# Two-layer trunk of feed-forward, convolution, gated recurrence and forgetting attention

A Trainium2 kernel in Tile, and a series of changes to it. Each change is traced through the code, then its result is given.

The kernel keeps 512 tokens transposed in `xT` and runs two layers of feed-forward, mixer, feed-forward. `stream` loads weight rows by DMA, splits them into F32R `hi` and `lo` parts and accumulates three matmuls per product in PSUM banks taken by tag from `BANKS`. The norm is applied late: `xh` and `xl` hold x times gain, while `end_norm` makes `self.inv`, which scales results as they leave PSUM. The mixer runs two interleaved `hgrn` generators, forgetting attention over eight heads with a score lookahead, and a three-tap convolution. Tiles rotate through tagged slots, dependencies between engines are derived from the tile accesses, and added scheduling edges keep activations behind their table loads.

## The inputs

The reference program's inputs, by name, type and shape:

~~~text
x: float32 [1, 512, 1024]
ffn1_norm: float32 [2, 1024]
ffn1_w_in: float32 [2, 1024, 5632]
ffn1_w_out: float32 [2, 2816, 1024]
mix_norm: float32 [2, 1024]
w_mix_in: float32 [2, 1024, 3336]
conv_w: float32 [2, 3, 256]
hgrn_lb_logits: float32 [2, 256]
hgrn_out_gain: float32 [2, 64]
fox_q_gain: float32 [2, 64]
fox_k_gain: float32 [2, 64]
fox_f_bias: float32 [2, 8]
w_mix_out: float32 [2, 1024, 1024]
ffn2_norm: float32 [2, 1024]
ffn2_w_in: float32 [2, 1024, 5632]
ffn2_w_out: float32 [2, 2816, 1024]
~~~

## The kernel

This version passes the check below.

~~~python
from contextlib import ExitStack
import concourse.bass as bass
import concourse.tile as tile
from concourse import mybir
from concourse._compat import with_exitstack
from concourse.masks import make_identity
F32 = mybir.dt.float32
F32R = mybir.dt.float32r
BF16 = mybir.dt.bfloat16
U8 = mybir.dt.uint8
I32 = mybir.dt.int32
AF = mybir.ActivationFunctionType
ALU = mybir.AluOpType
AX = mybir.AxisListType
LNEXP = "natural_log_exp_and_others"
SILU = "silu_and_others"
NOSYNC = mybir.DependencyInfo(mybir.DependencyClass.NoSync, mybir.DependencyReason.DATA)
BANKS = {"mm": 3, "sc": 2, "pt": 2, "po": 1}
ACT_SCALES = (3,)
LOOK = 3
PREP = 0
P = 128
T = 512
D = 1024
DEPTH = 2
KD = D // P
FF = 2816
NFF = FF // P
EPS = 1e-6
CH = 64
NCH = T // CH
HD = 64
NH = 8
C_X, C_B, C_C, H_Q, H_F, H_I, H_G = (256 * i for i in range(7))
F_Q, F_K, F_V, F_F = 1792, 2304, 2816, 3328
class Trunk:
    def __init__(self, ctx, tc):
        self.tc = tc
        self.nc = tc.nc
        nc = self.nc
        self.const = ctx.enter_context(tc.tile_pool(name="const", bufs=1))
        self.res = ctx.enter_context(tc.tile_pool(name="res", bufs=1))
        self.wp = ctx.enter_context(tc.tile_pool(name="wp", bufs=1))
        self.ps = ctx.enter_context(
            tc.tile_pool(name="ps", bufs=1, space=bass.MemoryType.PSUM)
        )
        self.ident = self.const.tile([P, P], F32, tag="ident", name="ident")
        make_identity(nc, self.ident)
        self.ones_mean = self.const.tile([P, P], F32, tag="ones_mean", name="ones_mean")
        nc.vector.memset(self.ones_mean, 1.0 / D)
        self.epsc = self.const.tile([P, 1], F32, tag="epsc", name="epsc")
        nc.vector.memset(self.epsc, EPS)
        self.xT = self.res.tile([P, KD, T], F32, tag="xT", name="xT")
        self.xh = [
            self.res.tile([P, T], F32R, tag=f"xh{k}", name=f"xh{k}") for k in range(KD)
        ]
        self.xl = [
            self.res.tile([P, T], F32R, tag=f"xl{k}", name=f"xl{k}") for k in range(KD)
        ]
        self.uid = 0
        self.ntog = 0
        self.tab, self.tab_users = None, []
    def build_consts(self):
        nc = self.nc
        c = self.const
        self.ones_r = c.tile([1, P], F32, tag="ones_r", name="ones_r")
        nc.vector.memset(self.ones_r, 1.0)
        self.ones_blk = c.tile([P, P], F32, tag="ones_blk", name="ones_blk")
        nc.vector.memset(self.ones_blk, 0.0)
        for h in range(2):
            nc.vector.memset(self.ones_blk[64 * h : 64 * h + 64, 64 * h : 64 * h + 64], 1.0 / 64)
        self.smask = c.tile([P, T], F32, tag="smask", name="smask")
        nc.vector.memset(self.smask, 1.0)
        nc.vector.memset(self.smask.rearrange("p (c t) -> p c t", t=CH)[:, :, 0:1], 0.0)
        self.identb = c.tile([P, P], BF16, tag="identb", name="identb")
        nc.vector.tensor_copy(self.identb, self.ident)
        self.utri = c.tile([P, T], F32R, tag="utri", name="utri")
        self.maskb = c.tile([P, P], BF16, tag="maskb", name="maskb")
        self.lmask = c.tile([P, 6, P], U8, tag="lmask", name="lmask")
        with self.tc.tile_pool(name="ctmp", bufs=1) as tp:
            ft = tp.tile([P, P], I32, tag="ft", name="ft")
            pt = tp.tile([P, P], I32, tag="pt", name="pt")
            nc.gpsimd.iota(ft, pattern=[[1, P]], base=0, channel_multiplier=0)
            nc.gpsimd.iota(pt, pattern=[[0, P]], base=0, channel_multiplier=1)
            ftf = tp.tile([P, P], F32, tag="ftf", name="ftf")
            ptf = tp.tile([P, P], F32, tag="ptf", name="ptf")
            nc.vector.tensor_copy(ftf, ft)
            nc.vector.tensor_copy(ptf, pt)
            x = tp.tile([P, P], I32, tag="x", name="x")
            nc.vector.tensor_tensor(x, ft, pt, op=ALU.bitwise_xor)
            xf = tp.tile([P, P], F32, tag="xf", name="xf")
            nc.vector.tensor_copy(xf, x)
            later = tp.tile([P, P], F32, tag="later", name="later")
            nc.vector.tensor_tensor(later, ftf, ptf, op=ALU.is_gt)
            a = tp.tile([P, P], F32, tag="a", name="a")
            b = tp.tile([P, P], F32, tag="b", name="b")
            for l in range(1, 7):
                nc.vector.tensor_scalar(a, xf, scalar1=float(2 ** (l - 1)), scalar2=None, op0=ALU.is_ge)
                nc.vector.tensor_scalar(b, xf, scalar1=float(2**l), scalar2=None, op0=ALU.is_lt)
                nc.vector.tensor_mul(a, a, b)
                nc.vector.tensor_mul(self.lmask[:, l - 1, :], a, later)
            nc.vector.tensor_scalar(self.maskb, later, scalar1=-1e30, scalar2=None, op0=ALU.mult)
            nc.vector.tensor_tensor(self.utri[:, :P], ftf, ptf, op=ALU.is_ge)
            of = tp.tile([P, T - P], F32, tag="of", name="of")
            nc.vector.memset(of, 1.0)
            nc.vector.tensor_copy(self.utri[:, P:], of)
    def n(self, s):
        self.uid += 1
        return f"{s}_{self.uid}"
    def bank(self, tag):
        return self.ps.tile([P, T], F32, tag=tag, name=self.n(tag), bufs=BANKS[tag])
    def next4(self):
        self.ntog += 1
        return [self.bank(t) for t in (("mm", "mm", "mm", "po"), ("sc", "sc", "pt", "pt"))[self.ntog % 2]]
    def table(self, name):
        p = self.nc.scalar.preload_act_table_set(name)
        for user in self.tab_users:
            self.tc.add_manual_dep(p.ins, user, NOSYNC, reason="table order")
        self.tab_users = []
        self.tab = p.ins.name
    def act(self, out, in_, func, **kw):
        i = self.nc.scalar.activation(out, in_, func, **kw)
        if self.tab is not None:
            self.tc.add_manual_dep(i.ins, self.tab, NOSYNC, reason="table order")
        self.tab_users.append(i.ins.name)
    def granule(self, parts, kk):
        nc = self.nc
        st = self.wp.tile([P, 2, 520], F32, tag="st", name=self.n("st"), bufs=3)
        c = 0
        for ap in parts:
            w = ap.shape[1]
            nc.sync.dma_start(
                st[:, :kk, c : c + w], ap.rearrange("(k p) c -> p k c", p=P)
            )
            c += w
        res = []
        with self.tc.high_priority():
            step = kk if c * kk <= 528 else 1
            for j in range(0, kk, step):
                hi = self.wp.tile([P, 528], F32R, tag="hi", name=self.n("hi"), bufs=4)
                lo = self.wp.tile([P, 528], F32R, tag="lo", name=self.n("lo"), bufs=4)
                h3, l3 = (
                    a[:, : step * c].rearrange("p (k c) -> p k c", k=step) for a in (hi, lo)
                )
                nc.scalar.copy(h3, st[:, j : j + step, :c])
                nc.vector.tensor_sub(l3, st[:, j : j + step, :c], h3)
                res += [(h3[:, i, :], l3[:, i, :]) for i in range(step)]
        return res
    def mm3(self, acc, ah, al, bh, bl, first, last):
        nc = self.nc
        nc.tensor.matmul(acc, ah, bh, start=first, stop=False, skip_group_check=True)
        nc.tensor.matmul(acc, ah, bl, start=False, stop=False, skip_group_check=True)
        nc.tensor.matmul(acc, al, bh, start=False, stop=last, skip_group_check=True)
    def stream(self, jobs, parts_of, act, nk, mid=None):
        k = 0
        while k < nk:
            kk = min(2, nk - k)
            if mid is not None and k == 4:
                mid()
            rows = self.granule(parts_of(k, kk), kk)
            end = k + kk == nk
            order = (
                [(job, j) for job in jobs for j in range(kk)]
                if end
                else [(job, j) for j in range(kk) for job in jobs]
            )
            for (acc, cols, toks, *more), j in order:
                ah, al = act(k + j)
                hi, lo = rows[j]
                first, last = k + j == 0 and not more, end and j == kk - 1
                if toks is None:
                    self.mm3(acc, hi[:, cols], lo[:, cols], ah, al, first, last)
                else:
                    self.mm3(acc, ah[:, toks], al[:, toks], hi[:, cols], lo[:, cols], first, last)
            k += kk
    def xact(self, k):
        return self.xh[k], self.xl[k]
    def begin_norm(self, gain_ap):
        nc = self.nc
        self.gain = self.const.tile([P, KD], F32, tag="gain", name=self.n("gain"), bufs=2)
        nc.sync.dma_start(self.gain, gain_ap.rearrange("(k p) -> p k", p=P))
        self.sqacc = None
    def norm_part(self, j, pool):
        nc = self.nc
        xj = self.xT[:, j, :]
        nc.scalar.activation(self.xh[j], xj, AF.Copy, scale=self.gain[:, j : j + 1])
        nc.vector.scalar_tensor_tensor(
            out=self.xl[j], in0=xj, scalar=self.gain[:, j : j + 1], in1=self.xh[j],
            op0=ALU.mult, op1=ALU.subtract,
        )
        if j == 0:
            self.sqacc = self.res.tile([P, T], F32, tag="sqa", name=self.n("sqa"))
            nc.scalar.activation(self.sqacc, xj, AF.Square)
        else:
            sq = pool.tile([P, T], F32, tag="t", name=self.n("sq"), bufs=self.tb)
            nc.scalar.activation(sq, xj, AF.Square)
            nc.vector.tensor_add(self.sqacc, self.sqacc, sq)
    def rsqrt(self, out, v, r, t):
        nc = self.nc
        nc.scalar.activation(t, r, AF.Square)
        nc.vector.scalar_tensor_tensor(out=t, in0=v, scalar=EPS, in1=t, op0=ALU.add, op1=ALU.mult)
        nc.vector.tensor_scalar(t, t, scalar1=-0.5, scalar2=1.5, op0=ALU.mult, op1=ALU.add)
        nc.vector.tensor_mul(out, r, t)
    def end_norm(self, bank, pool):
        nc = self.nc
        nc.tensor.matmul(bank, self.ones_mean, self.sqacc, start=True, stop=True)
        r = pool.tile([P, T], F32, tag="t", name=self.n("nr"), bufs=self.tb)
        t = pool.tile([P, T], F32, tag="t", name=self.n("nt"), bufs=self.tb)
        self.table(LNEXP)
        self.act(r, bank, AF.Ln, bias=self.epsc)
        self.act(r, r, AF.Exp, scale=-0.5)
        self.inv = self.res.tile([P, T], F32, tag="inv", name=self.n("inv"))
        self.rsqrt(self.inv, bank, r, t)
    def ffn(self, w_in, w_out, next_gain):
        nc = self.nc
        tc = self.tc
        with tc.tile_pool(name=self.n("ffn"), bufs=1) as fp:
            self.tb = 3
            for half, (f0, nf) in enumerate(((0, 12), (12, NFF - 12))):
                gh, gl = {}, {}
                for f in range(f0, f0 + nf, 2):
                    banks = self.next4()
                    def parts(k, kk, f=f):
                        r = slice(k * P, (k + kk) * P)
                        return [
                            w_in[r, f * P : (f + 2) * P],
                            w_in[r, FF + f * P : FF + (f + 2) * P],
                        ]
                    self.stream(
                        [(bk, slice(c, c + P), None) for bk, c in zip(banks, (0, 256, 128, 384))],
                        parts, self.xact, KD,
                        (lambda: self.end_norm(self.bank("pt" if self.ntog % 2 == 0 else "mm"), fp))
                        if half == 0 and f == 0 else None,
                    )
                    if half == 0 and f == 0:
                        self.table(SILU)
                    for i in range(2):
                        pg, pu = banks[2 * i], banks[2 * i + 1]
                        gi = fp.tile([P, T], F32, tag="gi", name=self.n("gi"), bufs=2)
                        ui = fp.tile([P, T], F32, tag="ui", name=self.n("ui"), bufs=2)
                        nc.vector.tensor_mul(gi, pg, self.inv)
                        nc.vector.tensor_mul(ui, pu, self.inv)
                        self.act(gi, gi, AF.Silu)
                        nc.vector.tensor_mul(ui, gi, ui)
                        q = f + i - f0
                        gh[q] = fp.tile([P, T], F32R, tag=f"gh{q}", name=self.n("gh"))
                        gl[q] = fp.tile([P, T], F32R, tag=f"gl{q}", name=self.n("gl"))
                        nc.scalar.copy(gh[q], ui)
                        nc.vector.tensor_sub(gl[q], ui, gh[q])
                if half == 1 and next_gain is not None:
                    self.begin_norm(next_gain)
                for dg in range(2):
                    banks = self.next4()
                    def parts(k, kk, dg=dg):
                        r = slice((f0 + k) * P, (f0 + k + kk) * P)
                        return [w_out[r, dg * 512 : (dg + 1) * 512]]
                    self.stream(
                        [(bk, slice(c, c + P), None) for bk, c in zip(banks, (0, 128, 256, 384))],
                        parts, lambda k: (gh[k], gl[k]), nf,
                    )
                    for i in range(4):
                        j = dg * 4 + i
                        xj = self.xT[:, j, :]
                        nc.vector.scalar_tensor_tensor(
                            out=xj, in0=banks[i], scalar=0.5, in1=xj,
                            op0=ALU.mult, op1=ALU.add,
                        )
                        if half == 1 and next_gain is not None:
                            self.norm_part(j, fp)
    def lower_bounds(self, logits):
        nc = self.nc
        with self.tc.tile_pool(name="lbt", bufs=1) as tp:
            lg = tp.tile([P, DEPTH, 2], F32, tag="lg", name="lg")
            nc.sync.dma_start(lg, logits.rearrange("l (r p) -> p l r", p=P))
            m = tp.tile([P, 2], F32, tag="m", name="m")
            nc.vector.tensor_copy(m, lg[:, 0, :])
            for l in range(1, DEPTH):
                nc.vector.tensor_max(m, m, lg[:, l, :])
            e = tp.tile([P, DEPTH, 2], F32, tag="e", name="e")
            for l in range(DEPTH):
                nc.vector.tensor_sub(e[:, l, :], lg[:, l, :], m)
            self.act(e, e, AF.Exp)
            s = tp.tile([P, 2], F32, tag="s", name="s")
            nc.vector.tensor_copy(s, e[:, 0, :])
            for l in range(1, DEPTH):
                nc.vector.tensor_add(s, s, e[:, l, :])
            nc.vector.reciprocal(s, s)
            for l in range(DEPTH):
                nc.vector.tensor_mul(e[:, l, :], e[:, l, :], s)
            self.lb = self.const.tile([P, DEPTH, 2], F32, tag="lb", name="lb")
            self.lb1 = self.const.tile([P, DEPTH, 2], F32, tag="lb1", name="lb1")
            cum = tp.tile([P, 2], F32, tag="cum", name="cum")
            nc.vector.tensor_copy(cum, e[:, 0, :])
            for l in range(DEPTH):
                if l:
                    nc.vector.tensor_add(cum, cum, e[:, l, :])
                d = tp.tile([P, 2], F32, tag="d", name="d", bufs=2)
                nc.vector.tensor_sub(d, cum, e[:, 0, :])
                nc.vector.tensor_scalar(
                    self.lb[:, l, :], d, scalar1=0.0, scalar2=1.0, op0=ALU.max, op1=ALU.min
                )
                nc.vector.tensor_scalar(
                    self.lb1[:, l, :], self.lb[:, l, :], scalar1=-1.0, scalar2=1.0,
                    op0=ALU.mult, op1=ALU.add,
                )
            one = tp.tile([P, DEPTH, 2], F32, tag="one", name="one")
            nc.vector.tensor_scalar(
                one, self.lb1, scalar1=0.0, scalar2=-1e30, op0=ALU.is_equal, op1=ALU.mult
            )
            nc.vector.tensor_scalar(
                self.lb1, self.lb1, scalar1=2.0**-40, scalar2=None, op0=ALU.max
            )
            self.act(self.lb1, self.lb1, AF.Ln)
            nc.vector.tensor_add(self.lb1, self.lb1, one)
    def mix(self, l, w, w_out, conv_w, out_gain, q_gain, k_gain, f_bias, next_gain):
        nc, tc = self.nc, self.tc
        FM2 = [slice(0, P), slice(P, 2 * P)]
        TOK = [slice(c, c + P) for c in (0, 128, 256, 384)]
        with tc.tile_pool(name=self.n("mix"), bufs=1) as mp:
            col = lambda name, n: mp.tile([P, n], F32, tag=name, name=self.n(name))
            pair = lambda p, tag, dt=F32: [
                p.tile([P, T], dt, tag=f"{tag}{i}", name=self.n(tag)) for i in range(2)
            ]
            self.yh = pair(mp, "cyh", F32R) + pair(mp, "hyh", F32R)
            self.yl = pair(mp, "cyl", F32R) + pair(mp, "hyl", F32R)
            og, qkg, fb, cw = col("og", 1), col("qkg", 1), col("fb", NH), col("cw", 6)
            as_col = lambda v: v.rearrange("(p o) -> p o", o=1)
            for h in range(2):
                nc.gpsimd.dma_start(og[64 * h : 64 * h + 64, :], as_col(out_gain))
            nc.gpsimd.dma_start(qkg[:64, :], as_col(q_gain))
            nc.gpsimd.dma_start(qkg[64:, :], as_col(k_gain))
            nc.vector.tensor_scalar(qkg[:64, :], qkg[:64, :], scalar1=HD**-0.5, scalar2=None, op0=ALU.mult)
            nc.gpsimd.dma_start(fb, f_bias.partition_broadcast(P))
            for i in range(3):
                nc.gpsimd.dma_start(
                    cw[:, 2 * i : 2 * i + 2], conv_w[i].rearrange("(c p) -> p c", p=P)
                )
            def cols(*spans):
                return lambda k, kk: [w[k * P : (k + kk) * P, a : a + n] for a, n in spans]
            def features(spans, banks, mid=None):
                bs = [self.bank(t) for t in banks]
                self.stream(
                    [(b, c, None) for b, c in zip(bs, FM2)], cols(*spans), self.xact, KD, mid
                )
                return bs
            def tokens(a):
                bs = [self.bank("mm") for _ in range(2)]
                jobs = []
                for i in range(4):
                    acc = bs[i // 2][:, 256 * (i % 2) : 256 * (i % 2) + 256]
                    jobs.append((acc, slice(0, 256), TOK[i]) + ((False,) if i % 2 else ()))
                self.stream(jobs, cols((a, 256)), self.xact, KD)
                return bs
            with tc.tile_pool(name=self.n("hg"), bufs=1) as hp:
                self.tb = 8
                bz = features([(H_F, 256)], ("mm", "mm"), lambda: self.end_norm(self.bank("pt"), hp))
                bg = features([(H_G, 256)], ("mm", "po"))
                inv = self.inv
                z, q, sg = pair(hp, "z"), pair(hp, "q"), pair(hp, "sg")
                for i in range(2):
                    nc.vector.tensor_mul(z[i], bz[i], inv)
                for i in range(2):
                    nc.vector.tensor_mul(sg[i], bg[i], inv)
                self.table(SILU)
                for i in range(2):
                    self.act(sg[i], sg[i], AF.Silu)
                self.table(LNEXP)
                ib = self.bank("pt")
                for i in range(4):
                    nc.tensor.matmul(
                        ib[:, i : i + 1], inv[0:1, TOK[i]], self.ones_r[0:1, 0:1],
                        start=True, stop=True,
                    )
                self.invc, self.inv2 = col("invc", 4), col("inv2", 4)
                nc.vector.tensor_copy(self.invc, ib[:, 0:4])
                nc.vector.scalar_tensor_tensor(
                    out=self.inv2, in0=self.invc, scalar=1.0 / HD, in1=self.invc,
                    op0=ALU.mult, op1=ALU.mult,
                )
                bq = features([(H_Q, 256)], ("mm", "mm"))
                for i in range(2):
                    nc.vector.tensor_mul(q[i], bq[i], inv)
                bv = [self.bank(t) for t in ("mm", "mm", "mm", "po")]
                self.stream(
                    [(bv[i][:, :264], slice(0, 264), TOK[i]) for i in range(4)],
                    cols((H_I, 256), (F_F, 8)), self.xact, KD,
                )
                v = hp.tile([P, 4, 256], F32, tag="v", name=self.n("v"))
                zf = mp.tile([P, 4, NH], F32, tag="zf", name=self.n("zf"))
                for i in range(4):
                    nc.scalar.activation(
                        v[:, i, :], bv[i][:, :256], AF.Copy, scale=self.invc[:, i : i + 1]
                    )
                    nc.vector.scalar_tensor_tensor(
                        out=zf[:, i, :], in0=bv[i][:, 256:264], scalar=self.invc[:, i : i + 1],
                        in1=fb, op0=ALU.mult, op1=ALU.add,
                    )
                run = [self.hgrn(l, pr, hp, z[pr], q[pr], v, sg[pr], og) for pr in range(2)]
                while run:
                    for g in list(run):
                        if next(g, "end") == "end":
                            run.remove(g)
                self.fox_decay(mp, zf)
                half = [self.fox_qkv(mp, hf, tokens, TOK) for hf in range(1)]
            with tc.tile_pool(name=self.n("at"), bufs=1) as ap_:
                self.tb = 3
                self.yh += pair(ap_, "fyh0", F32R) + pair(ap_, "fyh1", F32R)
                self.yl += pair(ap_, "fyl0", F32R) + pair(ap_, "fyl1", F32R)
                self.fox_attend(ap_, 0, half[0], qkg)
                inv2 = ap_.tile([P, T], F32, tag="t", name=self.n("iv2"), bufs=self.tb)
                nc.scalar.activation(inv2, inv, AF.Square)
                def conv_in(i):
                    bx, bc = features([(C_X + i * P, P), (C_C + i * P, P)], ("mm", "mm"))
                    self.conv_in(ap_, i, bx, bc, inv2, cw)
                pass
                half.append(self.fox_qkv(mp, 1, tokens, TOK))
                self.fox_attend(ap_, 1, half[1], qkg)
                conv_in(0); conv_in(1)
                bb = features([(C_B, 256)], ("mm", "mm"))
                for i in range(2):
                    self.conv_out(ap_, i, bb[i])
                order = [2, 3, 4, 5, 0, 1, 6, 7]
                self.begin_norm(next_gain)
                self.ntog = 0
                for dg in range(4):
                    banks = [self.bank(t) for t in (("mm", "mm"), ("sc", "sc"), ("pt", "pt"), ("mm", "po"))[dg]]
                    self.stream(
                        [(bk, c, None) for bk, c in zip(banks, FM2)],
                        lambda k, kk, dg=dg: [
                            w_out[order[k] * P : (order[k] + kk) * P, dg * 256 : (dg + 1) * 256]
                        ],
                        lambda k: (self.yh[order[k]], self.yl[order[k]]), KD,
                    )
                    for i in range(2):
                        j = dg * 2 + i
                        nc.vector.tensor_add(self.xT[:, j, :], banks[i], self.xT[:, j, :])
                        self.norm_part(j, ap_)
    def conv_in(self, pool, i, px, pc, inv2, cw):
        nc = self.nc
        u = pool.tile([P, T], F32, tag="t", name=self.n("cu"), bufs=self.tb)
        y = pool.tile([P, T], F32, tag=f"cy{i}", name=self.n("cy"))
        nc.scalar.copy(y, px)
        nc.vector.tensor_mul(u, pc, inv2)
        nc.vector.tensor_mul(u, u, y)
        tap = lambda j: cw[:, 2 * j + i : 2 * j + i + 1]
        nc.scalar.activation(y, u, AF.Copy, scale=tap(2))
        nc.vector.scalar_tensor_tensor(
            out=y[:, 1:], in0=u[:, : T - 1], scalar=tap(1), in1=y[:, 1:], op0=ALU.mult, op1=ALU.add
        )
        nc.vector.scalar_tensor_tensor(
            out=y[:, 2:], in0=u[:, : T - 2], scalar=tap(0), in1=y[:, 2:], op0=ALU.mult, op1=ALU.add
        )
        self.cy = getattr(self, "cy", {})
        self.cy[i] = y
    def conv_out(self, pool, i, pb):
        nc = self.nc
        y = self.cy[i]
        u = pool.tile([P, T], F32, tag="t", name=self.n("cu"), bufs=self.tb)
        nc.vector.tensor_mul(u, pb, self.inv)
        nc.vector.tensor_mul(u, y, u)
        nc.scalar.copy(self.yh[i], u)
        nc.vector.tensor_sub(self.yl[i], u, self.yh[i])
    def hgrn(self, l, pr, hp, z, q, v, sg, og):
        nc = self.nc
        tmp = lambda: hp.tile([P, T], F32, tag="t", name=self.n("t"), bufs=self.tb)
        own = lambda tag, shape: hp.tile(shape, F32, tag=f"{tag}{pr}", name=self.n(tag))
        lb, lb1 = self.lb[:, l, pr : pr + 1], self.lb1[:, l, pr : pr + 1]
        h, t, n = tmp(), tmp(), tmp()
        nc.vector.tensor_scalar(h, z, scalar1=0.0, scalar2=0.5, op0=ALU.min, op1=ALU.mult)
        nc.vector.tensor_sub(t, h, z)
        self.act(h, h, AF.Exp)
        self.act(n, t, AF.Exp)
        lf, k, b = own("lf", [P, T]), own("k", [P, T]), own("b", [P, T])
        nc.vector.scalar_tensor_tensor(out=lf, in0=n, scalar=lb, in1=h, op0=ALU.mult, op1=ALU.add)
        nc.vector.tensor_add(n, n, h)
        self.act(lf, lf, AF.Ln)
        self.act(n, n, AF.Ln)
        nc.vector.tensor_sub(lf, lf, n)
        nc.vector.tensor_tensor_scan(b, self.smask, lf, 0.0, op0=ALU.mult, op1=ALU.add)
        nc.vector.tensor_sub(t, t, n)
        self.act(k, t, AF.Exp, bias=lb1)
        kb = own("kb", [P, T])
        nc.vector.scalar_tensor_tensor(
            out=kb, in0=t, scalar=lb1, in1=b, op0=ALU.add, op1=ALU.subtract
        )
        yield
        b3 = b.rearrange("p (c t) -> p c t", t=CH)
        kd = tmp()
        nc.vector.tensor_add(
            kd.rearrange("p (c t) -> p c t", t=CH),
            b3[:, :, CH - 1 : CH].to_broadcast([P, NCH, CH]),
            kb.rearrange("p (c t) -> p c t", t=CH),
        )
        self.act(kd, kd, AF.Exp)
        tb = self.bank("pt")
        for i in range(4):
            nc.tensor.transpose(tb[:, i * P : (i + 1) * P], kd[:, i * P : (i + 1) * P], self.ident)
        kt = tmp()
        nc.scalar.copy(kt, tb)
        dc = own("dc", [P, NCH])
        self.act(dc, b3[:, :, CH - 1], AF.Exp)
        nc.vector.memset(dc[:, 0:1], 0.0)
        qe = own("qe", [P, T])
        self.act(qe, b, AF.Exp)
        nc.vector.tensor_mul(qe, qe, q)
        yield
        U, dec, S = tmp(), tmp(), own("S", [P, HD, NCH])
        U3, dec3 = (a.rearrange("p (v c) -> p v c", c=NCH) for a in (U, dec))
        for par in range(2):
            ub = self.bank("pt")
            r = slice(CH * par, CH * par + CH)
            for hh in range(2):
                o = slice(64 * hh, 64 * hh + 64)
                for i in range(4):
                    nc.tensor.matmul(
                        ub[o, i * HD : (i + 1) * HD],
                        kt[r, i * P + 64 * hh : i * P + 64 * hh + 64],
                        v[r, i, pr * P + 64 * hh : pr * P + 64 * hh + 64], start=True, stop=True,
                    )
            nc.scalar.copy(
                U3[:, :, par::2], ub[:, :256].rearrange("p (i v) -> p v i", i=4)
            )
        nc.scalar.copy(dec3, dc.unsqueeze(1).to_broadcast([P, HD, NCH]))
        nc.vector.tensor_tensor_scan(
            S.rearrange("p v c -> p (v c)"), dec, U, 0.0, op0=ALU.mult, op1=ALU.add
        )
        yield
        A = own("A", [P, 2, 4, P])
        for lev in range(7):
            w = 2**lev // 2
            half = lambda a, i: a.rearrange("p (n two w) -> p n two w", two=2, w=w)[:, :, i, :]
            if lev == 0:
                eq, ek = q, k
            else:
                e = tmp()
                ref = b.rearrange("p (n s) -> p n s", s=2 * w)[:, :, w - 1 : w].to_broadcast(
                    [P, T // (2 * w), w]
                )
                if lev == 1:
                    nc.scalar.copy(half(e, 0), half(k, 0))
                    self.act(half(e, 1), half(lf, 1), AF.Exp)
                else:
                    nc.vector.tensor_add(half(e, 0), half(kb, 0), ref)
                    nc.vector.tensor_sub(half(e, 1), half(b, 1), ref)
                    self.act(e, e, AF.Exp)
                nc.vector.tensor_mul(half(e, 1), half(e, 1), half(q, 1))
                eq = ek = e
            for hh in range(2):
                sb = self.bank("sc")
                r = slice(64 * hh, 64 * hh + 64)
                for i in range(4):
                    c = slice(i * P, (i + 1) * P)
                    nc.tensor.matmul(sb[:, c], ek[r, c], eq[r, c], start=True, stop=True)
                if lev == 0:
                    nc.vector.tensor_mul(
                        A[:, hh], sb.rearrange("p (i t) -> p i t", i=4),
                        self.ident.unsqueeze(1).to_broadcast([P, 4, P]),
                    )
                else:
                    later = lambda a: half(a, 1).rearrange("p (i n) w -> p i n w", i=4)
                    nc.vector.copy_predicated(
                        later(A[:, hh].rearrange("p i t -> p (i t)")),
                        half(self.lmask[:, lev - 1, :], 1)
                        .unsqueeze(1)
                        .to_broadcast([P, 4, 64 // w, w]),
                        later(sb),
                    )
            yield
        ob = self.bank("po")
        for i in range(4):
            for hh in range(2):
                o = slice(64 * hh, 64 * hh + 64)
                nc.tensor.matmul(
                    ob[o, i * P : (i + 1) * P],
                    v[:, i, pr * P + 64 * hh : pr * P + 64 * hh + 64],
                    A[:, hh, i, :], start=True, stop=False, skip_group_check=True,
                )
                for c in (2 * i, 2 * i + 1):
                    if c:
                        nc.tensor.matmul(
                            ob[o, c * CH : (c + 1) * CH], S[o, :, c - 1],
                            qe[o, c * CH : (c + 1) * CH],
                            start=False, stop=c % 2 == 1, skip_group_check=True,
                        )
        o, sq, r, t = tmp(), tmp(), tmp(), tmp()
        nc.scalar.activation(sq, ob, AF.Square)
        nc.scalar.copy(o, ob)
        mb = self.bank("pt")
        nc.tensor.matmul(mb, self.ones_blk, sq, start=True, stop=True)
        self.act(r, mb, AF.Ln, bias=self.epsc)
        self.act(r, r, AF.Exp, scale=-0.5)
        self.rsqrt(r, mb, r, t)
        nc.vector.tensor_mul(o, o, r)
        nc.vector.scalar_tensor_tensor(out=o, in0=o, scalar=og, in1=sg, op0=ALU.mult, op1=ALU.mult)
        nc.scalar.copy(self.yh[2 + pr], o)
        nc.vector.tensor_sub(self.yl[2 + pr], o, self.yh[2 + pr])
    def fox_decay(self, mp, zf):
        nc = self.nc
        a = mp.tile([P, 4, NH], F32, tag="fa", name=self.n("fa"))
        lf = mp.tile([P, 4, NH], F32, tag="fl", name=self.n("fl"))
        nc.vector.scalar_tensor_tensor(out=a, in0=zf, scalar=-1.0, in1=zf, op0=ALU.mult, op1=ALU.min)
        self.act(a, a, AF.Exp)
        self.act(a, a, AF.Ln, bias=1.0)
        nc.vector.scalar_tensor_tensor(out=lf, in0=zf, scalar=0.0, in1=a, op0=ALU.min, op1=ALU.subtract)
        lh = mp.tile([P, 4, NH], F32R, tag="flh", name=self.n("flh"))
        ll = mp.tile([P, 4, NH], F32R, tag="fll", name=self.n("fll"))
        nc.scalar.copy(lh, lf)
        nc.vector.tensor_sub(ll, lf, lh)
        cb = self.bank("pt")
        for j in range(4):
            for part in (lh, ll):
                nc.tensor.matmul(
                    cb[:NH, j * P :], part[:, j, :], self.utri[:, : T - j * P],
                    start=j == 0 and part is lh, stop=j == 3 and part is ll,
                )
        self.negc = mp.tile([NH, 2, T], F32R, tag="negc", name=self.n("negc"))
        nc.scalar.activation(self.negc[:, 0, :], cb[:NH, :], AF.Copy, scale=-1.0)
        nc.vector.scalar_tensor_tensor(
            out=self.negc[:, 1, :], in0=cb[:NH, :], scalar=-1.0, in1=self.negc[:, 0, :],
            op0=ALU.mult, op1=ALU.subtract,
        )
    def fox_qkv(self, mp, hf, tokens, TOK):
        nc = self.nc
        qk = mp.tile([P, 4, 4, 2, HD], F32, tag="qk", name=self.n("qk"), bufs=2)
        for w, a in enumerate((F_Q, F_K)):
            for bi, bank in enumerate(tokens(a + 256 * hf)):
                src = bank.rearrange("p (i h d) -> p i h d", i=2, h=4)
                s8 = lambda tag: mp.tile([P, 2, 4], F32, tag=tag, name=self.n(tag), bufs=2)
                out = qk[:, 2 * bi : 2 * bi + 2, :, w, :]
                m, r, t = s8("fm"), s8("fr"), s8("ft")
                nc.scalar.activation(out, src, AF.Square)
                nc.vector.reduce_sum(m, out, axis=AX.X)
                bc = lambda c: c[:, 2 * bi : 2 * bi + 2].unsqueeze(2).to_broadcast([P, 2, 4])
                nc.vector.tensor_mul(m, m, bc(self.inv2))
                self.act(r, m, AF.Ln, bias=self.epsc)
                self.act(r, r, AF.Exp, scale=-0.5)
                self.rsqrt(r, m, r, t)
                nc.vector.tensor_mul(r, r, bc(self.invc))
                nc.vector.tensor_mul(out, src, r.unsqueeze(3).to_broadcast([P, 2, 4, HD]))
        V = mp.tile([P, 4, 4, 2, HD], F32R, tag="V", name=self.n("V"), bufs=2)
        for bi, bank in enumerate(tokens(F_V + 256 * hf)):
            for i in (2 * bi, 2 * bi + 1):
                src = bank[:, 256 * (i % 2) : 256 * (i % 2) + 256].rearrange("p (h d) -> p h d", d=HD)
                sc = self.invc[:, i : i + 1]
                nc.scalar.activation(V[:, i, :, 0, :], src, AF.Copy, scale=sc)
                nc.vector.scalar_tensor_tensor(
                    out=V[:, i, :, 1, :], in0=src, scalar=sc, in1=V[:, i, :, 0, :],
                    op0=ALU.mult, op1=ALU.subtract,
                )
        return qk, V
    def fox_prep(self, pool, h, qk, g):
        nc = self.nc
        tl = lambda p, tag: pool.tile([p, T], F32R, tag=tag, name=self.n(tag), bufs=2)
        QA, QB, KA, KB = tl(P, "QA"), tl(66, "QB"), tl(P, "KA"), tl(66, "KB")
        nc.sync.dma_start(KB[64:66, :].bitcast(F32), self.negc[h : h + 1, :, :].bitcast(F32))
        nc.gpsimd.memset(QB[64:66, :].bitcast(F32), 1.0)
        b = self.bank("pt")
        for i in range(4):
            nc.tensor.transpose(
                b[:, i * P : (i + 1) * P], qk[:, i, h % 4].rearrange("p w d -> p (w d)"), self.ident
            )
        nc.scalar.activation(QA[:64, :], b[:64, :], AF.Copy, scale=g[:64, :])
        nc.scalar.activation(KA[64:, :], b[64:, :], AF.Copy, scale=g[64:, :])
        nc.sync.dma_start(QB[:64, :].bitcast(F32), QA[:64, :].bitcast(F32))
        nc.sync.dma_start(KA[:64, :].bitcast(F32), KA[64:, :].bitcast(F32))
        nc.vector.scalar_tensor_tensor(
            out=QA[64:, :], in0=b[:64, :], scalar=g[:64, :], in1=QA[:64, :],
            op0=ALU.mult, op1=ALU.subtract,
        )
        nc.vector.scalar_tensor_tensor(
            out=KB[:64, :], in0=b[64:, :], scalar=g[64:, :], in1=KA[64:, :],
            op0=ALU.mult, op1=ALU.subtract,
        )
        return QA, QB, KA, KB
    def fox_attend(self, pool, hf, qkv, g):
        nc = self.nc
        qk, V = qkv
        tl = lambda tag, n: pool.tile([P, T], F32, tag=tag, name=self.n(tag), bufs=n)
        def scores(ops, i):
            QA, QB, KA, KB = ops
            c, n = slice(i * P, (i + 1) * P), (i + 1) * P
            sb = self.bank("sc")
            nc.tensor.matmul(sb[:, :n], QA[:, c], KA[:, :n], start=True, stop=False)
            nc.tensor.matmul(sb[:, :n], QB[:, c], KB[:, :n], start=False, stop=False)
            nc.tensor.matmul(sb[:, c], self.identb, self.maskb, start=False, stop=True)
            s1 = lambda tag: pool.tile([P, 1], F32, tag=tag, name=self.n(tag), bufs=3)
            nm, rs = s1("nm"), s1("rs")
            nc.vector.tensor_reduce(nm, sb[:, :n], axis=AX.X, op=ALU.max, negate=True)
            pb = tl("P", 3)
            self.act(pb[:, :n], sb[:, :n], AF.Exp, bias=nm, accum_out=rs)
            nc.vector.reciprocal(rs, rs)
            if i in ACT_SCALES:
                nc.scalar.activation(pb[:, :n], pb[:, :n], AF.Copy, scale=rs)
            else:
                nc.vector.tensor_scalar(pb[:, :n], pb[:, :n], scalar1=rs, scalar2=None, op0=ALU.mult)
            return pb
        heads = range(4 * hf, 4 * hf + 4)
        items = [(h, i) for h in heads for i in range(4)]
        ops = {heads[0]: self.fox_prep(pool, heads[0], qk, g)}
        pb = {it: scores(ops[heads[0]], it[1]) for it in items[:LOOK]}
        for n, (h, i) in enumerate(items):
            if i == PREP and h + 1 in heads:
                ops[h + 1] = self.fox_prep(pool, h + 1, qk, g)
            if n + LOOK < len(items):
                h2, i2 = items[n + LOOK]
                pb[h2, i2] = scores(ops[h2], i2)
            if i % 2 == 0:
                PH, PL = (
                    pool.tile([P, 4, 2, P], F32R, tag=t_, name=self.n(t_), bufs=2)
                    for t_ in ("PH", "PL")
                )
            if i == 0:
                ob = self.bank("po")
            tb = self.bank("pt")
            p = pb.pop((h, i))
            for j in range(i + 1):
                nc.tensor.transpose(tb[:, j * P : (j + 1) * P], p[:, j * P : (j + 1) * P], self.ident)
            t3 = tb.rearrange("p (j t) -> p j t", j=4)[:, : i + 1, :]
            nc.scalar.copy(PH[:, : i + 1, i % 2, :], t3)
            nc.vector.tensor_sub(PL[:, : i + 1, i % 2, :], t3, PH[:, : i + 1, i % 2, :])
            if i % 2 == 0:
                continue
            t0 = (i - 1) * P
            for j in range(i + 1):
                u = 1 if j == i else 0
                for part in (PH, PL):
                    nc.tensor.matmul(
                        ob[:, t0 + u * P : t0 + 2 * P],
                        V[:, j, h % 4].rearrange("p a d -> p (a d)"),
                        part[:, j, u:, :].rearrange("p i t -> p (i t)"),
                        start=j == 0 and part is PH, stop=j == i and part is PL,
                    )
            if i < 3:
                continue
            r = slice(64 * (h % 2), 64 * (h % 2) + 64)
            if h % 2 == 0:
                fo = tl("fo", 1)
            ft = tl("t", self.tb)
            nc.scalar.copy(ft[r, :], ob[64:, :])
            nc.vector.tensor_add(fo[r, :], ob[:64, :], ft[r, :])
            if h % 2:
                kt = 4 + h // 2
                nc.scalar.copy(self.yh[kt], fo)
                nc.vector.tensor_sub(self.yl[kt], fo, self.yh[kt])
    def load_x(self, x, gain):
        nc = self.nc
        with self.tc.tile_pool(name="xin", bufs=1) as xp:
            self.tb = 2
            xs = []
            for c in range(4):
                t = xp.tile([P, 4, 256], F32, tag=f"xs{c}", name=f"xs{c}")
                (nc.sync, nc.scalar)[c % 2].dma_start(
                    t, x[0, :, c * 256 : (c + 1) * 256].rearrange("(i p) d -> p i d", p=P)
                )
                xs.append(t)
            self.begin_norm(gain)
            for j in range(KD):
                b = self.bank(("mm", "sc", "pt")[j % 3])
                for i in range(4):
                    nc.tensor.transpose(
                        b[:, i * P : (i + 1) * P],
                        xs[j // 2][:, i, (j % 2) * P : (j % 2) * P + P], self.ident,
                    )
                nc.scalar.copy(self.xT[:, j, :], b)
                self.norm_part(j, xp)
            self.build_consts()
    def store_x(self, out):
        nc = self.nc
        with self.tc.tile_pool(name="xout", bufs=1) as xp:
            for i in range(4):
                for h in range(2):
                    b = self.bank("mm")
                    for q in range(4):
                        nc.tensor.transpose(
                            b[:, q * P : (q + 1) * P],
                            self.xT[:, h * 4 + q, i * P : (i + 1) * P], self.ident,
                        )
                    o = xp.tile([P, 512], F32, tag="o", name=self.n("o"), bufs=4)
                    if h:
                        nc.vector.tensor_copy(o, b)
                    else:
                        nc.scalar.copy(o, b)
                    nc.sync.dma_start(
                        out[0, i * P : (i + 1) * P, h * 512 : (h + 1) * 512], o
                    )
@with_exitstack
def trunk_kernel(
    ctx, tc, x, ffn1_norm, ffn1_w_in, ffn1_w_out, mix_norm, w_mix_in, conv_w,
    hgrn_lb_logits, hgrn_out_gain, fox_q_gain, fox_k_gain, fox_f_bias, w_mix_out,
    ffn2_norm, ffn2_w_in, ffn2_w_out, out,
):
    k = Trunk(ctx, tc)
    k.load_x(x, ffn1_norm[0])
    k.lower_bounds(hgrn_lb_logits)
    for l in range(DEPTH):
        k.ffn(ffn1_w_in[l], ffn1_w_out[l], mix_norm[l])
        k.mix(
            l, w_mix_in[l], w_mix_out[l], conv_w[l], hgrn_out_gain[l], fox_q_gain[l],
            fox_k_gain[l], fox_f_bias[l], ffn2_norm[l],
        )
        k.ffn(ffn2_w_in[l], ffn2_w_out[l], ffn1_norm[l + 1] if l + 1 < DEPTH else None)
    k.store_x(out)
_INS = [
    "x", "ffn1_norm", "ffn1_w_in", "ffn1_w_out", "mix_norm", "w_mix_in", "conv_w",
    "hgrn_lb_logits", "hgrn_out_gain", "fox_q_gain", "fox_k_gain", "fox_f_bias",
    "w_mix_out", "ffn2_norm", "ffn2_w_in", "ffn2_w_out",
]
def kernel(**inputs):
    import numpy as np
    import concourse.bacc as bacc
    from concourse.bass_utils import run_bass_kernel_spmd
    nc = bacc.Bacc("TRN2", target_bir_lowering=False, num_devices=1)
    arrays, args = {}, []
    for name in _INS:
        a = np.ascontiguousarray(inputs[name])
        arrays[f"in_{name}_dram"] = a
        args.append(
            nc.dram_tensor(
                f"in_{name}_dram", a.shape, mybir.dt.from_np(a.dtype), kind="ExternalInput"
            ).ap()
        )
    out = nc.dram_tensor("out_0_dram", (1, T, D), F32, kind="ExternalOutput").ap()
    with tile.TileContext(nc) as tc:
        trunk_kernel(tc, *args, out)
    r = run_bass_kernel_spmd(nc, [arrays], core_ids=[0])
    return r.results[0]["out_0_dram"]
~~~

## The check

Each version is built for the chip and then run in the instruction-level simulator with its race detector on. The run must end, and the outputs must be finite and agree with the reference within bounds. A version can fail by a data race (a PSUM bank conflict among them), a semaphore race, a deadlock, NaN or inf, wrong values, a read of memory that it has not written, or a refusal by the build. The simulator fills memory that was never written with NaN and refuses most reads of bytes that still belong to an earlier tile. Tile gives a tile its slot at its first write; tiles of one tag take their slots in the order in which the code first writes them, while other ready work may be reordered; a deadlock over slots is found when the kernel is built.

## Change 1, to the kernel above

~~~diff
--- before.py
+++ after.py
@@ -652,8 +652,8 @@
         nc = self.nc
         tl = lambda p, tag: pool.tile([p, T], F32R, tag=tag, name=self.n(tag), bufs=2)
         QA, QB, KA, KB = tl(P, "QA"), tl(66, "QB"), tl(P, "KA"), tl(66, "KB")
-        nc.sync.dma_start(KB[64:66, :].bitcast(F32), self.negc[h : h + 1, :, :].bitcast(F32))
-        nc.gpsimd.memset(QB[64:66, :].bitcast(F32), 1.0)
+        nc.gpsimd.dma_start(KB[64:66, :], self.negc[h : h + 1, :, :])
+        nc.scalar.copy(QB[64:66, :], self.smask[64:66, 1:2].to_broadcast([2, T]))
         b = self.bank("pt")
         for i in range(4):
             nc.tensor.transpose(
@@ -661,8 +661,8 @@
             )
         nc.scalar.activation(QA[:64, :], b[:64, :], AF.Copy, scale=g[:64, :])
         nc.scalar.activation(KA[64:, :], b[64:, :], AF.Copy, scale=g[64:, :])
-        nc.sync.dma_start(QB[:64, :].bitcast(F32), QA[:64, :].bitcast(F32))
-        nc.sync.dma_start(KA[:64, :].bitcast(F32), KA[64:, :].bitcast(F32))
+        nc.gpsimd.dma_start(QB[:64, :], QA[:64, :])
+        nc.gpsimd.dma_start(KA[:64, :], KA[64:, :])
         nc.vector.scalar_tensor_tensor(
             out=QA[64:, :], in0=b[:64, :], scalar=g[:64, :], in1=QA[:64, :],
             op0=ALU.mult, op1=ALU.subtract,
~~~

The change issues the three copies in `fox_prep` from the gpsimd queue on F32R views instead of sync on F32 views, and fills `QB[64:66]` by a ScalarE copy from `smask`. Two things are to be checked: whether F32R-to-F32R copies on that queue deliver the values the matmuls need, and whether `smask[64:66, 1:2]` holds 1.0 when `QB` is filled.

Each of the three copies has an F32R tile on both sides. The Trainium skill, page "DMA: Bandwidth & Descriptors", counts every copy into float32r as a cast and gives casts to the GpSimd queue, which is the queue that `nc.gpsimd.dma_start` uses. The sources were already produced as F32R: `negc` by ScalarE and VectorE in `fox_decay`, `QA[:64, :]` and `KA[64:, :]` by ScalarE. Converting such a value to F32R again leaves it unchanged. Each copy reads a tile written earlier in the trace and is itself a writer that the matmuls on `QB`, `KA` and `KB` wait for.

`build_consts` fills all 128 by 512 elements of `smask` with 1.0, then zeroes column 0 of each chunk of 64: columns 0, 64, up to 448. Column 1 keeps 1.0 on every partition. `load_x` calls `build_consts` before the layer loop, and `hgrn` only reads the tile. The ScalarE copy spreads partitions 64 and 65 over 512 columns, and 1.0 is exact in F32R, so each `negc` part enters the score once.

Verdict: it passes the check.

Result: the version passed the check.

## Change 2, on top of change 1

~~~diff
--- before.py
+++ after.py
@@ -16,9 +16,6 @@
 SILU = "silu_and_others"
 NOSYNC = mybir.DependencyInfo(mybir.DependencyClass.NoSync, mybir.DependencyReason.DATA)
 BANKS = {"mm": 3, "sc": 2, "pt": 2, "po": 1}
-ACT_SCALES = (3,)
-LOOK = 3
-PREP = 0
 P = 128
 T = 512
 D = 1024
@@ -353,8 +350,8 @@
                 return bs
             with tc.tile_pool(name=self.n("hg"), bufs=1) as hp:
                 self.tb = 8
-                bz = features([(H_F, 256)], ("mm", "mm"), lambda: self.end_norm(self.bank("pt"), hp))
-                bg = features([(H_G, 256)], ("mm", "po"))
+                bz = features([(H_F, 256)], ("mm", "mm"))
+                bg = features([(H_G, 256)], ("mm", "po"), lambda: self.end_norm(self.bank("pt"), hp))
                 inv = self.inv
                 z, q, sg = pair(hp, "z"), pair(hp, "q"), pair(hp, "sg")
                 for i in range(2):
@@ -407,19 +404,16 @@
                 self.yh += pair(ap_, "fyh0", F32R) + pair(ap_, "fyh1", F32R)
                 self.yl += pair(ap_, "fyl0", F32R) + pair(ap_, "fyl1", F32R)
                 self.fox_attend(ap_, 0, half[0], qkg)
+                half.append(self.fox_qkv(mp, 1, tokens, TOK))
+                self.fox_attend(ap_, 1, half[1], qkg)
                 inv2 = ap_.tile([P, T], F32, tag="t", name=self.n("iv2"), bufs=self.tb)
                 nc.scalar.activation(inv2, inv, AF.Square)
-                def conv_in(i):
+                for i in range(2):
                     bx, bc = features([(C_X + i * P, P), (C_C + i * P, P)], ("mm", "mm"))
                     self.conv_in(ap_, i, bx, bc, inv2, cw)
-                pass
-                half.append(self.fox_qkv(mp, 1, tokens, TOK))
-                self.fox_attend(ap_, 1, half[1], qkg)
-                conv_in(0); conv_in(1)
                 bb = features([(C_B, 256)], ("mm", "mm"))
                 for i in range(2):
                     self.conv_out(ap_, i, bb[i])
-                order = [2, 3, 4, 5, 0, 1, 6, 7]
                 self.begin_norm(next_gain)
                 self.ntog = 0
                 for dg in range(4):
@@ -427,9 +421,9 @@
                     self.stream(
                         [(bk, c, None) for bk, c in zip(banks, FM2)],
                         lambda k, kk, dg=dg: [
-                            w_out[order[k] * P : (order[k] + kk) * P, dg * 256 : (dg + 1) * 256]
+                            w_out[k * P : (k + kk) * P, dg * 256 : (dg + 1) * 256]
                         ],
-                        lambda k: (self.yh[order[k]], self.yl[order[k]]), KD,
+                        lambda k: (self.yh[k], self.yl[k]), KD,
                     )
                     for i in range(2):
                         j = dg * 2 + i
@@ -550,20 +544,26 @@
                 r = slice(64 * hh, 64 * hh + 64)
                 for i in range(4):
                     c = slice(i * P, (i + 1) * P)
-                    nc.tensor.matmul(sb[:, c], ek[r, c], eq[r, c], start=True, stop=True)
+                    if lev == 0:
+                        nc.tensor.matmul(sb[:, c], ek[r, c], eq[r, c], start=True, stop=True)
+                    else:
+                        nc.tensor.matmul(
+                            sb[:, i * 64 : (i + 1) * 64], ek[r, c], half(eq[r, c], 1),
+                            start=True, stop=True,
+                        )
                 if lev == 0:
                     nc.vector.tensor_mul(
                         A[:, hh], sb.rearrange("p (i t) -> p i t", i=4),
                         self.ident.unsqueeze(1).to_broadcast([P, 4, P]),
                     )
                 else:
-                    later = lambda a: half(a, 1).rearrange("p (i n) w -> p i n w", i=4)
+                    g = 64 // w
                     nc.vector.copy_predicated(
-                        later(A[:, hh].rearrange("p i t -> p (i t)")),
-                        half(self.lmask[:, lev - 1, :], 1)
-                        .unsqueeze(1)
-                        .to_broadcast([P, 4, 64 // w, w]),
-                        later(sb),
+                        half(A[:, hh].rearrange("p i t -> p (i t)"), 1).rearrange(
+                            "p (i n) w -> p i n w", i=4
+                        ),
+                        half(self.lmask[:, lev - 1, :], 1).unsqueeze(1).to_broadcast([P, 4, g, w]),
+                        sb[:, :256].rearrange("p (i n w) -> p i n w", i=4, w=w),
                     )
             yield
         ob = self.bank("po")
@@ -689,20 +689,17 @@
             pb = tl("P", 3)
             self.act(pb[:, :n], sb[:, :n], AF.Exp, bias=nm, accum_out=rs)
             nc.vector.reciprocal(rs, rs)
-            if i in ACT_SCALES:
-                nc.scalar.activation(pb[:, :n], pb[:, :n], AF.Copy, scale=rs)
-            else:
-                nc.vector.tensor_scalar(pb[:, :n], pb[:, :n], scalar1=rs, scalar2=None, op0=ALU.mult)
+            nc.vector.tensor_scalar(pb[:, :n], pb[:, :n], scalar1=rs, scalar2=None, op0=ALU.mult)
             return pb
         heads = range(4 * hf, 4 * hf + 4)
         items = [(h, i) for h in heads for i in range(4)]
         ops = {heads[0]: self.fox_prep(pool, heads[0], qk, g)}
-        pb = {it: scores(ops[heads[0]], it[1]) for it in items[:LOOK]}
+        pb = {items[0]: scores(ops[heads[0]], 0)}
         for n, (h, i) in enumerate(items):
-            if i == PREP and h + 1 in heads:
+            if i == 1 and h + 1 in heads:
                 ops[h + 1] = self.fox_prep(pool, h + 1, qk, g)
-            if n + LOOK < len(items):
-                h2, i2 = items[n + LOOK]
+            if n + 1 < len(items):
+                h2, i2 = items[n + 1]
                 pb[h2, i2] = scores(ops[h2], i2)
             if i % 2 == 0:
                 PH, PL = (
~~~

The change defers `end_norm` and `inv2`, restores natural `w_out` order, shortens score lookahead to one, and computes only later-half columns in `hgrn` levels above zero. Two things are to be checked: whether the packed columns of `sb[:, :256]` match the positions `copy_predicated` writes in `A`, and whether every reader of `self.inv` follows `end_norm` in its new place.

At level `lev`, `w` is 2^(lev-1), and `half(eq[r, c], 1)` takes 64/w runs of w columns from block i, 64 in all. Run n, offset x lands in `sb` column 64i + n·w + x and stands for query 128i + 2wn + w + x. `sb[:, :256]` is read back as (i, n, w), and the later half of `A` is split with `i=4` into the same 64/w runs per block, so positions agree. `lmask` requires t > s with top differing bit lev-1, which puts t in that half; level 0 wrote the rest of `A`. The four matmuls share a bank on disjoint columns, and by the Trainium skill, page "PSUM — Partial Sum Buffer", a start clears written-bits, not data.

`mid()` fires once, at k == 4 of 0, 2, 4, 6, inside the `bg` stream. Both streams multiply `xh` and `xl`, which hold no `inv`. `inv = self.inv` is printed after `bg`, and `z`, `sg`, `ib`, `q`, `inv2` and `conv_out` come later. Banks held then are three `mm`, one `po` and one `pt`, within 3, 1 and 2.

Verdict: it passes the check.

Result: the version passed the check.

## Change 3, to the kernel above

~~~diff
--- before.py
+++ after.py
@@ -653,7 +653,7 @@
         tl = lambda p, tag: pool.tile([p, T], F32R, tag=tag, name=self.n(tag), bufs=2)
         QA, QB, KA, KB = tl(P, "QA"), tl(66, "QB"), tl(P, "KA"), tl(66, "KB")
         nc.sync.dma_start(KB[64:66, :].bitcast(F32), self.negc[h : h + 1, :, :].bitcast(F32))
-        nc.gpsimd.memset(QB[64:66, :].bitcast(F32), 1.0)
+        nc.gpsimd.memset(QB[64:66, :], 1.0)
         b = self.bank("pt")
         for i in range(4):
             nc.tensor.transpose(
~~~

The change drops the `bitcast(F32)` from the gpsimd memset in `fox_prep`, so that it writes `QB[64:66, :]` as F32R. Two things are to be checked: whether the build accepts a gpsimd memset whose output dtype is F32R, and whether both rows of `QB` hold exactly 1.0 before the matmul with `KB` reads them.

`tl` declares `QB` as `pool.tile([p, T], F32R, ...)` with 66 partitions, so the view `QB[64:66, :]` handed to the memset carries dtype F32R. The other memsets in the file fill F32 tiles: `ones_mean`, `epsc`, `ones_r`, `ones_blk`, `smask`, `of` and `dc`. F32R is a matmul operand format, and the MEMSET instruction has no legal form that writes it, whichever engine issues it. The dtype is examined while the instruction is being built. The first `fox_prep` is reached at layer 0 from `self.fox_attend(ap_, 0, half[0], qkg)`, for `heads[0]`. The copy into `KB[64:66, :]` just above has F32 views on both sides and is accepted; the memset is the next instruction built.

As for the values, two rows of 512 elements would get 1.0, whose mantissa bits are all zero, so F32R loses nothing, and `QB[:64, :]` is written on other partitions. The matmul of `QB` with `KB` comes later, in `scores`, and is never built. The instruction's form alone is illegal, and construction of the program stops there, at head 0.

Verdict: the build refuses it.

Result: the version was refused by the build.

~~~text
AssertionError: memset: ap has dtype dt.float32r, which MEMSET cannot write (the compiler back end fails NEFF generation with NCC_IXCG864, an ISA check); memset a float32 bitcast of the access pattern instead, ap.bitcast(dt.float32), which fills it with the constant's float32 bits (a float32r matmul truncates the low 12 mantissa bits of whatever the tile holds)
  line 797, in trunk_kernel: k.mix(
  line 409, in mix: self.fox_attend(ap_, 0, half[0], qkg)
  line 699, in fox_attend: ops = {heads[0]: self.fox_prep(pool, heads[0], qk, g)}
  line 656, in fox_prep: nc.gpsimd.memset(QB[64:66, :], 1.0)
~~~

## Change 4, on top of change 2

~~~diff
--- before.py
+++ after.py
@@ -527,43 +527,36 @@
                 eq, ek = q, k
             else:
                 e = tmp()
-                ref = b.rearrange("p (n s) -> p n s", s=2 * w)[:, :, w - 1 : w].to_broadcast(
-                    [P, T // (2 * w), w]
-                )
+                blk = lambda a: a.rearrange("p (n two w) -> p n two w", two=2, w=2 ** (lev - 1))
                 if lev == 1:
-                    nc.scalar.copy(half(e, 0), half(k, 0))
-                    self.act(half(e, 1), half(lf, 1), AF.Exp)
+                    nc.scalar.copy(blk(e)[:, :, 0, :], blk(k)[:, :, 0, :])
+                    self.act(blk(e)[:, :, 1, :], blk(lf)[:, :, 1, :], AF.Exp)
                 else:
-                    nc.vector.tensor_add(half(e, 0), half(kb, 0), ref)
-                    nc.vector.tensor_sub(half(e, 1), half(b, 1), ref)
-                    self.act(e, e, AF.Exp)
-                nc.vector.tensor_mul(half(e, 1), half(e, 1), half(q, 1))
+                    nb, w = T >> lev, 2 ** (lev - 1)
+                    b4 = b.rearrange("p (n s) -> p n s", s=2 * w)
+                    nc.vector.tensor_sub(
+                        e.rearrange("p (n s) -> p n s", s=2 * w), b4,
+                        b4[:, :, w - 1 : w].to_broadcast([P, nb, 2 * w]),
+                    )
+                    self.act(blk(e)[:, :, 0, :], blk(e)[:, :, 0, :], AF.Exp, scale=-1.0)
+                    self.act(blk(e)[:, :, 1, :], blk(e)[:, :, 1, :], AF.Exp)
+                    nc.vector.tensor_mul(blk(e)[:, :, 0, :], blk(e)[:, :, 0, :], blk(k)[:, :, 0, :])
+                nc.vector.tensor_mul(blk(e)[:, :, 1, :], blk(e)[:, :, 1, :], blk(q)[:, :, 1, :])
                 eq = ek = e
             for hh in range(2):
                 sb = self.bank("sc")
                 r = slice(64 * hh, 64 * hh + 64)
                 for i in range(4):
                     c = slice(i * P, (i + 1) * P)
-                    if lev == 0:
-                        nc.tensor.matmul(sb[:, c], ek[r, c], eq[r, c], start=True, stop=True)
-                    else:
-                        nc.tensor.matmul(
-                            sb[:, i * 64 : (i + 1) * 64], ek[r, c], half(eq[r, c], 1),
-                            start=True, stop=True,
-                        )
+                    nc.tensor.matmul(sb[:, c], ek[r, c], eq[r, c], start=True, stop=True)
+                s3 = sb.rearrange("p (i t) -> p i t", i=4)
                 if lev == 0:
                     nc.vector.tensor_mul(
-                        A[:, hh], sb.rearrange("p (i t) -> p i t", i=4),
-                        self.ident.unsqueeze(1).to_broadcast([P, 4, P]),
+                        A[:, hh], s3, self.ident.unsqueeze(1).to_broadcast([P, 4, P])
                     )
                 else:
-                    g = 64 // w
                     nc.vector.copy_predicated(
-                        half(A[:, hh].rearrange("p i t -> p (i t)"), 1).rearrange(
-                            "p (i n) w -> p i n w", i=4
-                        ),
-                        half(self.lmask[:, lev - 1, :], 1).unsqueeze(1).to_broadcast([P, 4, g, w]),
-                        sb[:, :256].rearrange("p (i n w) -> p i n w", i=4, w=w),
+                        A[:, hh], self.lmask[:, lev - 1 : lev, :].to_broadcast([P, 4, P]), s3
                     )
             yield
         ob = self.bank("po")
@@ -652,8 +645,8 @@
         nc = self.nc
         tl = lambda p, tag: pool.tile([p, T], F32R, tag=tag, name=self.n(tag), bufs=2)
         QA, QB, KA, KB = tl(P, "QA"), tl(66, "QB"), tl(P, "KA"), tl(66, "KB")
-        nc.gpsimd.dma_start(KB[64:66, :], self.negc[h : h + 1, :, :])
-        nc.scalar.copy(QB[64:66, :], self.smask[64:66, 1:2].to_broadcast([2, T]))
+        nc.sync.dma_start(KB[64:66, :].bitcast(F32), self.negc[h : h + 1, :, :].bitcast(F32))
+        nc.gpsimd.memset(QB[64:66, :].bitcast(F32), 1.0)
         b = self.bank("pt")
         for i in range(4):
             nc.tensor.transpose(
@@ -661,8 +654,8 @@
             )
         nc.scalar.activation(QA[:64, :], b[:64, :], AF.Copy, scale=g[:64, :])
         nc.scalar.activation(KA[64:, :], b[64:, :], AF.Copy, scale=g[64:, :])
-        nc.gpsimd.dma_start(QB[:64, :], QA[:64, :])
-        nc.gpsimd.dma_start(KA[:64, :], KA[64:, :])
+        nc.sync.dma_start(QB[:64, :].bitcast(F32), QA[:64, :].bitcast(F32))
+        nc.sync.dma_start(KA[:64, :].bitcast(F32), KA[64:, :].bitcast(F32))
         nc.vector.scalar_tensor_tensor(
             out=QA[64:, :], in0=b[:64, :], scalar=g[:64, :], in1=QA[:64, :],
             op0=ALU.mult, op1=ALU.subtract,
~~~

The change rebuilds the `hgrn` level factors from `b` and `k` rather than `kb`, uses full-width score matmuls and masks, and returns `fox_prep` to F32-view sync copies and a gpsimd memset. Two things are to be checked: whether both halves of `e` hold the right decay factors at every level, and whether the broadcast `lmask` selects exactly that level's entries of `A`.

`b` is the running sum of `lf`, reset by `smask` every 64 columns, and blocks of 2w reach at most 64 columns at level 6. At levels 2 to 6 `e` becomes b minus b at offset w-1 of its block. The first half is then exp with `scale=-1.0`, times `k`: k_s·exp(ref - b_s). The second half is exp(b_t - ref) times `q`. Their product is k_s·q_t·exp(b_t - b_s). Since `lb` is clamped to at most 1, b does not rise within a chunk beyond rounding, and both exponents are at most 0 up to that. At level 1, w is 1, so the first factor is `k`, and b_1 - b_0 is `lf` at the odd column, which is never a chunk start.

The matmul contracts 64 features and puts s on partitions and t on columns, 128 by 128 for each of four blocks in one bank. `lmask[:, lev - 1 : lev, :]` is [128, 1, 128] with the same axes, repeated over the four blocks to match `A[:, hh]` and `s3`. It holds t > s with t xor s in [2^(lev-1), 2^lev), so products inside one half are computed but not copied. Level 0 wrote every entry of `A` first.

Verdict: it passes the check.

Result: the version passed the check.

## Change 5, on top of change 2

~~~diff
--- before.py
+++ after.py
@@ -16,6 +16,9 @@
 SILU = "silu_and_others"
 NOSYNC = mybir.DependencyInfo(mybir.DependencyClass.NoSync, mybir.DependencyReason.DATA)
 BANKS = {"mm": 3, "sc": 2, "pt": 2, "po": 1}
+ACT_SCALES = (3,)
+LOOK = 3
+PREP = 0
 P = 128
 T = 512
 D = 1024
@@ -350,8 +353,8 @@
                 return bs
             with tc.tile_pool(name=self.n("hg"), bufs=1) as hp:
                 self.tb = 8
-                bz = features([(H_F, 256)], ("mm", "mm"))
-                bg = features([(H_G, 256)], ("mm", "po"), lambda: self.end_norm(self.bank("pt"), hp))
+                bz = features([(H_F, 256)], ("mm", "mm"), lambda: self.end_norm(self.bank("pt"), hp))
+                bg = features([(H_G, 256)], ("mm", "po"))
                 inv = self.inv
                 z, q, sg = pair(hp, "z"), pair(hp, "q"), pair(hp, "sg")
                 for i in range(2):
@@ -414,6 +417,7 @@
                 bb = features([(C_B, 256)], ("mm", "mm"))
                 for i in range(2):
                     self.conv_out(ap_, i, bb[i])
+                order = [2, 3, 4, 5, 0, 1, 6, 7]
                 self.begin_norm(next_gain)
                 self.ntog = 0
                 for dg in range(4):
@@ -652,8 +656,8 @@
         nc = self.nc
         tl = lambda p, tag: pool.tile([p, T], F32R, tag=tag, name=self.n(tag), bufs=2)
         QA, QB, KA, KB = tl(P, "QA"), tl(66, "QB"), tl(P, "KA"), tl(66, "KB")
-        nc.gpsimd.dma_start(KB[64:66, :], self.negc[h : h + 1, :, :])
-        nc.scalar.copy(QB[64:66, :], self.smask[64:66, 1:2].to_broadcast([2, T]))
+        nc.sync.dma_start(KB[64:66, :].bitcast(F32), self.negc[h : h + 1, :, :].bitcast(F32))
+        nc.gpsimd.memset(QB[64:66, :].bitcast(F32), 1.0)
         b = self.bank("pt")
         for i in range(4):
             nc.tensor.transpose(
@@ -661,8 +665,8 @@
             )
         nc.scalar.activation(QA[:64, :], b[:64, :], AF.Copy, scale=g[:64, :])
         nc.scalar.activation(KA[64:, :], b[64:, :], AF.Copy, scale=g[64:, :])
-        nc.gpsimd.dma_start(QB[:64, :], QA[:64, :])
-        nc.gpsimd.dma_start(KA[:64, :], KA[64:, :])
+        nc.sync.dma_start(QB[:64, :].bitcast(F32), QA[:64, :].bitcast(F32))
+        nc.sync.dma_start(KA[:64, :].bitcast(F32), KA[64:, :].bitcast(F32))
         nc.vector.scalar_tensor_tensor(
             out=QA[64:, :], in0=b[:64, :], scalar=g[:64, :], in1=QA[:64, :],
             op0=ALU.mult, op1=ALU.subtract,
@@ -694,12 +698,12 @@
         heads = range(4 * hf, 4 * hf + 4)
         items = [(h, i) for h in heads for i in range(4)]
         ops = {heads[0]: self.fox_prep(pool, heads[0], qk, g)}
-        pb = {items[0]: scores(ops[heads[0]], 0)}
+        pb = {it: scores(ops[heads[0]], it[1]) for it in items[:LOOK]}
         for n, (h, i) in enumerate(items):
-            if i == 1 and h + 1 in heads:
+            if i == PREP and h + 1 in heads:
                 ops[h + 1] = self.fox_prep(pool, h + 1, qk, g)
-            if n + 1 < len(items):
-                h2, i2 = items[n + 1]
+            if n + LOOK < len(items):
+                h2, i2 = items[n + LOOK]
                 pb[h2, i2] = scores(ops[h2], i2)
             if i % 2 == 0:
                 PH, PL = (
~~~

The change moves `end_norm` back into the first stream, sets score lookahead to three with `PREP` at zero, adds an unused `order` list, and returns `fox_prep` to F32-view sync copies and a gpsimd memset. Two things are to be checked: whether the three `P` slots can be recycled under that lookahead, and whether `ops[h2]` exists and keeps its slots whenever `scores` uses it.

Three `P` tiles, for items 0 to 2, exist before the loop. In pass n, `scores` of item n+3 is printed ahead of the transposes that read item n. Its first write to the new tile, the Exp into `pb[:, :n]`, needs item n's slot. Those transposes need item n's scaled tile, `ident` and one of two `pt` banks; a `pt` bank returns after the copies into `PH` and `PL` of earlier items, or after the reads in `fox_prep`. None of these reads the tile of item n+3, so the transposes proceed as ready work, the slot frees and the Exp follows. Meanwhile the waiting scores occupy one of two `sc` banks.

At `i == PREP`, which is 0, `ops[h + 1]` is built. The first use of it is item (h+1, 0), scored at i == 1. At (h+1, 0) `fox_prep` for h+2 comes before `scores` of (h+1, 3), yet it takes the slots of head h, whose last scores, (h, 3), were traced at (h, 0). The two slots of `QA`, `QB`, `KA` and `KB` then hold heads h+1 and h+2, so `ops[h2]` stays whole.

Verdict: it passes the check.

Result: the version passed the check.
